# A change to a kernel

A Trainium2 kernel in raw Bass. Each change is traced through the code before it is run; then its result is given, and at the end why.

## The inputs

From the reference program:

~~~python
D_MODEL = 1024
BATCH = 1
SEQ = 256
DEPTH = 2
EPS = 1e-6
CONV_WIDTH = 4
LRU_WIDTH = D_MODEL // 2
LRU_BLOCKS = 8
LRU_BLOCK = LRU_WIDTH // LRU_BLOCKS
LRU_C = 8.0
ATT_HEAD_DIM = 64
ATT_Q_HEADS = (D_MODEL // 2) // ATT_HEAD_DIM
ATT_KV_HEADS = 2
ATT_GROUPS = ATT_Q_HEADS // ATT_KV_HEADS
ATT_Q_WIDTH = ATT_Q_HEADS * ATT_HEAD_DIM
ATT_KV_WIDTH = ATT_KV_HEADS * ATT_HEAD_DIM
WINDOW = 128
ROPE_THETA = 10000.0
EVEN_IN_COLS = 2 * LRU_WIDTH + ATT_Q_WIDTH + 2 * ATT_KV_WIDTH
EVEN_MIX_WIDTH = LRU_WIDTH + ATT_Q_WIDTH
D_FF_DENSE = 2816
GDN_HEADS = 8
GDN_HEAD_DIM = 128
GDN_WIDTH = GDN_HEADS * GDN_HEAD_DIM
GDN_CHUNK = 64
ODD_IN_COLS = 4 * GDN_WIDTH + 2 * GDN_HEADS
N_EXPERTS = 8
TOP_K = 2
D_FF_EXPERT = 3584
N_EVEN = (DEPTH + 1) // 2
N_ODD = DEPTH // 2
HEAD_DIM = 64
N_HEADS = D_MODEL // HEAD_DIM
HEADS_A = (N_HEADS * 3) // 8
HEADS_B = N_HEADS // 4
HEADS_C = N_HEADS - HEADS_A - HEADS_B
D_A = HEADS_A * HEAD_DIM
D_B = HEADS_B * HEAD_DIM
CONV_A_WIDTH = 31
def setup_inputs(seed=0):
    out = dict(first_inputs(seed))
    for name, value in second_inputs(seed + 1).items():
        if name != "x":
            out[name + "_2"] = value
    return out
def setup_inputs(seed=0):
    import zlib
    import numpy as np
    out = dict(_drawn_inputs(seed))
    spreads = {}
    factors = {'e_k_norm': 7.249}
    for name, (base, spread) in spreads.items():
        noise = np.random.default_rng([zlib.crc32(name.encode()), seed]).standard_normal(out[name].shape)
        drawn = base * np.exp(spread * noise) if base else spread * noise
        out[name] = jnp.asarray(drawn.astype(out[name].dtype))
    for name, factor in factors.items():
        out[name] = (out[name] * factor).astype(out[name].dtype)
    return out
~~~

## The kernel

This version passes the check below. Parts that the changes do not touch are left out, as marked.

~~~python
from contextlib import ExitStack
import numpy as np
import concourse.bass as bass
from concourse import mybir
F32 = mybir.dt.float32
F32R = mybir.dt.float32r
I32 = mybir.dt.int32
ALU = mybir.AluOpType
ACT = mybir.ActivationFunctionType
AX = mybir.AxisListType
P = 128
SEQ, D = 256, 1024
NT = SEQ // P
KT = D // P
HALF = 512
# ... lines 16 to 20 left out
HQ, HKV, DH = 8, 2, 64
# ... lines 22 to 25 left out
FU = 256
NU = DFF // FU
PIECE = KT * FU
GH = 8
NLEV = 7
NE, FE = 8, 3584
FC = 512
NC = FE // FC
# ... lines 34 to 75 left out
def place(nc, ctx, w):
    m = Place()
    def sb(name, width, dt=F32):
        return ctx.enter_context(nc.sbuf_tensor(name, [P, width], dt))
    def cut(t, at, *dims):
        n = 1
        for d in dims:
            n *= d
        ap = t[:, at:at + n]
        if len(dims) == 2:
            return ap.rearrange("p (a b) -> p a b", b=dims[1])
        if len(dims) == 3:
            return ap.rearrange("p (a b c) -> p a b c", b=dims[1], c=dims[2])
        return ap
    m.w = w
    m.sig = Signals(nc, ctx)
    m.ps = [ctx.enter_context(nc.psum_tensor(f"bank{i}", [P, HALF], F32)) for i in range(8)]
# ... lines 93 to 108 left out
    m.q_int = sb("q_int", 2, I32)
    with nc.sbuf_tensor("mslot3", [P, KT * HALF], F32) as mslot3, nc.sbuf_tensor("xn", [P, NT * D], F32) as xn, \
            nc.sbuf_tensor("xT", [P, KT * SEQ], F32) as xT:
        m.mslot.append(mslot3)
# ... lines 113 to 120 stand in the diff
    f0 = R - 3 * PIECE
    m.splits = {u: i for i, u in enumerate((1, 4, 6, 7, 9))}
    rows = m.xn.rearrange("p t d -> p (t d)")
    m.diag, m.scales = rows[:, 0:SEQ], rows[:, SEQ:2 * SEQ]
    m.fslot = [m.scr(f0 + i * PIECE, PIECE) for i in range(3)]
    m.whi = [sb(f"weights_hi{i}", PIECE, F32R) for i in range(3)]
    m.wlo = [sb(f"weights_lo{i}", PIECE, F32R) for i in range(3)]
# ... lines 128 to 133 stand in the diff
    pe.matmul(out, stationary[0], moving[1], start=False, stop=False)
    return pe.matmul(out, stationary[1], moving[0], start=False, stop=stop)
def mix_blocks(w):
    def cols(t, a, b):
# ... lines 138 to 159 left out
def block_used(eng, m, i):
    eng.wait_ge(m.sig[f"m_used{i % 4}"], i // 4 + 1)
def block_in(pe, m, i):
    pe.wait_ge(m.sig[f"m_in{i % 4}"], 16 * (i // 4 + 1))
def ffn_piece(kind, u):
    if isinstance(u, int) and u == 0 and kind != "down":
        return {"gate": 0, "up": 1}[kind]
    if isinstance(u, int) and u == NU - 1 and kind == "down":
        return 3 * NU - 1
    return 3 * u + {"gate": -1, "down": 3, "up": 1}[kind]
# ... lines 170 to 176 stand in the diff
    dn = w_down.rearrange("(k p) n -> p k n", p=P)
    inner = lambda i: m.fslot[i].rearrange("p (k f) -> p k f", k=KT)
    def free(kind, u):
        if isinstance(u, int) and u == 0:
            if v > 0:
                sp.wait_ge(s["f_lo"], 3 * NU * (v - 1) + ffn_piece(kind, NU - 1) + 1)
        elif isinstance(u, int):
            sp.wait_ge(s["f_lo"], 3 * NU * v + ffn_piece(kind, u - 1) + 1)
        elif kind == "down":
            sp.wait_ge(s["f_lo"], 3 * NU * v + 3 * u + 1)
        else:
            sp.wait_ge(s["f_lo"], 3 * NU * v + 3 * u - {"gate": 3, "up": 1}[kind])
    def gate(u):
        free("gate", u)
        sp.dma_start(inner(0), g[:, :, bass.ds(u * FU, FU)]).then_inc(s["f_gin"], 16)
    def up_(u):
        free("up", u)
        sp.dma_start(inner(1), up[:, :, bass.ds(u * FU, FU)]).then_inc(s["f_uin"], 16)
    def down(u):
        free("down", u)
# ... lines 197 to 202 stand in the diff
    up_(1)
    for u, block in enumerate(ahead, 1):
        gate(u + 1)
        down(u)
        load_block(sp, m, block)
        up_(u + 1)
    with sp.Fori(1 + len(ahead), NU - 1) as u:
        gate(u + 1)
        down(u)
        up_(u + 1)
    down(NU - 1)
def add_residual(dve, m, t, half, psum, scale=None):
    r = m.res[:, t, half * HALF:(half + 1) * HALF]
    if scale is None:
        last = dve.tensor_tensor(r, psum[:, :], r, ALU.add)
    else:
        last = dve.scalar_tensor_tensor(r, psum[:, :], scale, r, ALU.mult, ALU.add)
# ... lines 220 to 229 left out
    bank = k // 2 + {0: 0, AFTER_EXPERTS: 3}.get(u, 2)
# ... lines 231 to 240 left out
def norm_scale(dve, m, u, t):
# ... lines 242 to 244 left out
    cols = slice(0, D) if t == 0 else slice(0, HALF)
    dve.tensor_scalar(m.xn[:, t, cols], m.res[:, t, cols], m.rstd[t], None, ALU.mult).then_inc(m.sig["n_xn_d"], 1)
def ffn_entry_dve(dve, m, u, gain, v, scale):
    s = m.sig
    for k in range(KT):
        dve.wait_ge(s["n_xh"], KT // 2 * m.splits[u] + k // 2 + 1)
        dve.scalar_tensor_tensor(m.xl[:, k, :], turned(m, u, k),
                                 gain[:, k:k + 1], m.xh[:, k, :], ALU.mult, ALU.subtract).then_inc(s["n_xl"], 1)
# ... lines 253 to 258 left out
        last = dve.tensor_scalar(m.diag[:, t * P:(t + 1) * P], m.c["ident"], m.rstd[t], None, ALU.mult)
# ... lines 260 to 289 left out
    act.activation(m.part1, m.ss1a, ACT.Copy, scale=1.0 / D, bias=EPS)
# ... lines 291 to 307 left out
    act.activation(m.part1, m.ss1a, ACT.Copy, scale=1.0 / D, bias=EPS)
    for k in range(KT):
        act.wait_ge(s["n_tr"], rows_turned(m, u) + k // 2 + 1)
        last = act.activation(m.xh[:, k, :], turned(m, u, k), ACT.Copy, scale=gain[:, k:k + 1])
# ... lines 312 to 319 left out
def norm_act(act, m, u, gain):
# ... lines 321 to 323 left out
    act.activation(m.xn[:, 1, HALF:D], m.res[:, 1, HALF:D], ACT.Copy, scale=m.rstd[1]).then_inc(s["n_xn_a"], 1)
# ... lines 325 to 331 left out
def norm_pe(pe, m, u, t):
# ... lines 333 to 336 left out
    rows = m.res if raw else m.xn
# ... lines 338 to 347 left out
        last = pe.transpose(turned(m, u, k)[:, t * P:(t + 1) * P], rows[:, t, k * P:(k + 1) * P], m.c["ident"])
        if t == 1 and k % 2 == 1:
            last.then_inc(s["n_tr"], 1)
def xT_in(pe, m, u, k):
    n = scaled(m, u)
    side = "n_xT_d" if k // 2 % 2 == 0 else "n_xT_a"
    pe.wait_ge(m.sig[side], 4 * n + k // 4 * 2 + k % 2 + 1)
# ... lines 355 to 357 left out
        for half in range(2):
# ... lines 359 to 372 left out
    for half in range(2):
# ... lines 374 to 379 left out
    for half in range(2):
        block_used(dve, m, i + half)
        add_residual(dve, m, 1, half, m.ps[banks[2 + half]])
def ffn_pe(pe, m, v, u_in, u_out):
    s, at = m.sig, v * NU
    def parts(i, n):
        return [t[i][:, :].rearrange("p (k n) -> p k n", n=n) for t in (m.whi, m.wlo)]
    def split_in(kind, u, side="f_lo"):
        pe.wait_ge(s[side], 3 * at + ffn_piece(kind, u) + 1)
    def inner(kind, u, bank, done, arriving=False):
        hi, lo = parts(ffn_place(v, kind, u), FU)
        tiles = range(FU // P)
        cols = lambda j: slice(j * P, (j + 1) * P)
        def wide(j, k):
            both = m.x2[:, k].rearrange("p i t -> p (i t)")
            pe.matmul(m.ps[bank + j][:, :], hi[:, k, cols(j)], both, start=(k == 0), stop=False)
        def narrow(j):
            for k in range(KT):
                last = pe.matmul(m.ps[bank + j][:, 0:SEQ], lo[:, k, cols(j)], m.xh[:, k, :],
                                 start=False, stop=(k == KT - 1))
            last.then_inc(s[done], 1)
        if arriving:
            for k in range(KT):
                pe.wait_ge(s["n_xl"], KT * m.splits[u_in] + k + 1)
                for j in tiles:
                    wide(j, k)
            split_in(kind, u)
            for j in tiles:
                narrow(j)
            return
        for j in tiles:
            for k in range(KT):
                wide(j, k)
            if j == 0:
                split_in(kind, u)
            narrow(j)
# ... lines 416 to 425 left out
    def down_part(u, t, half, first, final):
        hi, lo = parts(ffn_place(v, "down", NU - 1 if final else None), D)
        hh, hl = ffn_hidden(m, last=final)
        cols, tok = slice(half * HALF, (half + 1) * HALF), slice(t * P, (t + 1) * P)
# ... lines 430 to 434 left out
    def down(u, first=False):
        split_in("down", u)
        pe.wait_ge(s["f_h"], u + at + 1)
        for t in range(NT):
            for half in range(2):
                last = down_part(u, t, half, first, False)
        last.then_inc(s["f_ddone"], 1)
# ... lines 442 to 446 left out
    down(0, first=True)
# ... lines 448 to 456 left out
    for t, half in ((0, 0), (0, 1), (1, 0)):
# ... lines 458 to 460 left out
    for half in range(2):
        down_part(NU - 1, 0, half, False, True).then_inc(s["f_out"], 1)
    for half in range(2):
        if half == 1:
            down_part(NU - 2, 1, half, False, False)
        last = down_part(NU - 1, 1, half, False, True)
# ... lines 467 to 472 left out
def ffn_hidden(m, last):
    if last:
        x2 = m.x2.rearrange("p k i t -> p (k i t)")
# ... lines 476 to 480 left out
    gate = 1 if v == SWAPPED else 0
# ... lines 482 to 505 left out
    dve.tensor_tensor(m.wlo[to][:, :], m.fslot[i], m.whi[to][:, :], ALU.subtract).then_inc(m.sig["f_lo"], 1)
# ... lines 507 to 509 left out
    halves = [slice(j * SEQ, (j + 1) * SEQ) for j in range(FU // P)]
# ... lines 511 to 513 left out
        for j, cols in enumerate(halves):
# ... lines 515 to 546 left out
    f.silu, f.h, f.glow, f.ulow = (flat[:, i * HALF:(i + 1) * HALF] for i in range(4))
# ... lines 548 to 552 left out
    halves = [slice(j * SEQ, (j + 1) * SEQ) for j in range(FU // P)]
    def gate(u):
        for j, cols in enumerate(halves):
# ... lines 556 to 563 left out
    def hidden(u, last=False):
        hh, hl = (flat(t) for t in ffn_hidden(m, last))
        for j, cols in enumerate(halves):
            dve.wait_ge(s["f_ucopy"], 2 * (u + at) + j + 1)
            dve.tensor_tensor(f.ulow[:, cols], m.ps[2 + j][:, 0:SEQ], f.ulow[:, cols], ALU.add)
        dve.drain().then_inc(s["f_usum"], 2)
        dve.wait_ge(s["f_silu"], u + at + 1)
        dve.tensor_tensor(f.h, f.ulow, f.silu, ALU.mult)
        dve.drain()
        if not last and not (v == 0 and isinstance(u, int) and u == 0):
            dve.wait_ge(s["f_ddone"], u + at)
        dve.tensor_copy(hh, f.h)
        dve.drain()
        dve.tensor_tensor(hl, f.h, hh, ALU.subtract).then_inc(s["f_h"], 1)
# ... lines 578 to 593 left out
    for half in range(2):
# ... lines 595 to 639 left out
    e.aa, e.th, e.hh = (m.scr(i * 1024, LT, SEQ) for i in range(4, 7))
# ... lines 641 to 662 left out
    for part in (range(KT // 2), range(KT // 2, KT)):
# ... lines 664 to 697 left out
        rows = slice((h % 2) * DH, (h % 2 + 1) * DH)
# ... lines 699 to 703 left out
        last = score(0, h, 4 + h % 2, (h // 2) * P)
    last.then_inc(s["e_sc"], 1)
    for h in range(HQ):
        last = score(1, h, (6, 2)[h // 4] + h % 2, (h // 2 % 2) * 2 * P)
# ... lines 708 to 713 left out
    for bank, name in ((0, "w_a"), (2, "w_i")):
# ... lines 715 to 720 left out
        last = pe.transpose(m.ps[6 + h // 4][:, (h % 4) * P:(h % 4 + 1) * P], e.p0[:, h, :], c["ident"])
# ... lines 722 to 746 left out
    def out(t, half, ks, start=False, stop=False):
# ... lines 748 to 753 left out
    for half in range(2):
        block_in(pe, m, B_EVEN + 4 + half)
        out(0, half, range(LT, KT), start=True)
    pe.wait_ge(s["e_dve"], E_DVE["od", 1])
    for half in range(2):
        out(1, half, range(LT, KT), start=True)
    pe.wait_ge(s["e_dve"], E_DVE["ylru", 1])
    for half in range(2):
        out(0, half, range(LT), stop=True).then_inc(s["o_done"], 1)
# ... lines 763 to 769 left out
    act.activation(e.lexp, e.lmag, ACT.Exp, scale=-1.0).then_inc(s["e_act"], 1)
# ... lines 771 to 785 left out
    for bank, out, bias, wait in ((0, e.rg, "b_a", 1), (2, e.gi, "b_i", 2)):
# ... lines 787 to 797 left out
    for i, bank in ((3, 0), (5, 2)):
# ... lines 799 to 855 left out
        last = dve.tensor_copy(e.kd[:, t].rearrange("p h (a d) -> p h a d", a=2), bc(k, 2, 2))
# ... lines 857 to 898 left out
        last = dve.scalar_tensor_tensor(p0[:, b], m.ps[4 + b][:, :].rearrange("p (a k) -> p a k", a=4), DH ** -0.5,
                                        bc(c["window"][:, P:2 * P], 1, 4), ALU.mult, ALU.add)
    last.then_inc(s["e_dve"], 1)
    lowest(0)
    for half in range(2):
# ... lines 904 to 945 left out
    o.S, o.tmp = pair(14336)
# ... lines 947 to 955 left out
    o.v.update(ssq=o.v["x"], sdq=o.v["neg"], f=o.v["mag"], rb=o.v["ex"], br=o.v["z"], kdf=o.v["z2"], f2=o.v["sp"])
# ... lines 957 to 960 left out
def heads4(bank):
    return bank[:, :].rearrange("p (h e) -> p h e", h=4)
# ... lines 963 to 965 left out
    bank = 0 if name in RING[0] else 1
    return bank, RING[bank].index(name)
def ring_free(pe, m, name):
    bank, n = ring(name)
# ... lines 970 to 973 left out
    bank, n = ring(name)
# ... lines 975 to 991 left out
    def project(name, parts=(0, 1)):
# ... lines 993 to 1005 left out
    def gate(n, parts=(0, 1)):
        t, half = n // 2, n % 2
        i = B_ODD + 6 + half
        for part in parts:
# ... lines 1010 to 1017 left out
    def turn(name, src, t, heads):
        bank = ring_free(pe, m, name)
        for h in heads:
            last = pe.transpose(bank[:, (h % 4) * P:(h % 4 + 1) * P], src[:, h, tok(t)], c["ident"])
        last.then_inc(filled(m, name), 1)
    for k in range(1, NLEV):
        last = pe.transpose(at(6 + (k - 1) // 4, k - 1), c["level"][:, k * P:(k + 1) * P], c["ident"])
# ... lines 1025 to 1143 left out
        last = pe.matmul(at(2 + h // 4, h), o.KD[:, h, :], o.U[0][:, h, :], start=True, stop=True)
# ... lines 1145 to 1149 left out
        last = pe.matmul(at(2 + h // 4, h), o.kT[:, h, tok(1)], o.S[:, h, :], start=True, stop=True)
# ... lines 1151 to 1153 left out
        last = pe.matmul(at(4 + h // 4, h), o.AT[0][:, h, :], o.U[0][:, h, :], start=True, stop=True)
# ... lines 1155 to 1174 left out
        last = pe.matmul(at(6 + h // 4, h), o.AT[1][:, h, :], o.U[1][:, h, :], start=False, stop=True)
# ... lines 1176 to 1178 left out
    for half in range(2):
# ... lines 1180 to 1189 left out
def odd_act(act, m):
# ... lines 1191 to 1201 left out
    def silu(name):
        n = PROJECTED.index(name)
        act.wait_ge(s["d_conv"], n + 1)
        x = {"K": o.kT, "V": o.vT, "Q": o.qT}[name[0]][:, 2 * (n % 4):2 * (n % 4) + 2, :]
        act.activation(x, x, ACT.Silu).then_inc(s["d_silu"], 1)
        if name[0] != "V":
            act.drain()
            act.activation(o.sq[:, 2 * (n % 4):2 * (n % 4) + 2, :], x, ACT.Square).then_inc(s["d_sq"], 1)
# ... lines 1210 to 1222 left out
        last = act.activation(o.qdT[:, 4 * g:4 * g + 4, :], heads4(m.ps[4 + g]), ACT.Exp)
# ... lines 1224 to 1239 left out
    def turned(i):
        a = i % 4
        act.wait_ge(s["d_Tp"], i + 1)
        act.activation(o.T[a // 2][:, a % 2 * 4:a % 2 * 4 + 4, :], heads4(m.ps[3]), ACT.Copy).then_inc(s["d_T"], 1)
    def gate(n):
        ring_full(act, m, f"G{n}")
        t, half = n // 2, n % 2
# ... lines 1247 to 1263 left out
        last = act.activation(o.S[:, 4 * g:4 * g + 4, :], heads4(m.ps[2 + g]), ACT.Copy)
# ... lines 1265 to 1279 left out
    def turned_out(t, bank):
        act.wait_ge(s["d_otr"], t + 1)
        act.activation(o.yT[:, 0:4, t * P:(t + 1) * P], heads4(m.ps[bank]), ACT.Copy).then_inc(s["d_ota"], 1)
# ... lines 1283 to 1289 left out
def odd_dve(dve, m):
# ... lines 1291 to 1296 left out
    def taps(name):
        n = PROJECTED.index(name)
        x = {"K": o.kT, "V": o.vT, "Q": o.qT}[name[0]]
        first = {"K": GH, "V": 2 * GH, "Q": 0}[name[0]] + 2 * (n % 4)
# ... lines 1301 to 1303 left out
    def conv(name, parts=(0, 1)):
# ... lines 1305 to 1322 left out
    dve.tensor_tensor(levels, levels, bc(c["ident"], 1, NLEV - 1), ALU.add)
# ... lines 1324 to 1351 left out
        dve.scalar_tensor_tensor(o.LT[t], o.dec[t], 1.0, bc(c["before"], 1, GH), ALU.min, ALU.mult)
# ... lines 1353 to 1373 left out
        dve.tensor_tensor(o.LT[t][:, four(g), :], o.LT[t][:, four(g), :], bc(c["ident"], 1, 4),
                          ALU.add).then_inc(s["d_L"], 1)
# ... lines 1376 to 1384 left out
        bank = ring_full(dve, m, f"TRK{g}")
# ... lines 1386 to 1389 left out
        bank = ring_full(dve, m, f"TRV{a}")
# ... lines 1391 to 1424 left out
        for half in range(2):
# ... lines 1426 to 1444 left out
    def turned_out(t, bank):
        dve.wait_ge(s["d_otr"], t + 1)
        dve.tensor_copy(o.yT[:, 4:8, t * P:(t + 1) * P], heads4(m.ps[bank + 1])).then_inc(s["d_otd"], 1)
    solution(0)
    bank = ring_full(dve, m, "SSQ")
# ... lines 1450 to 1465 left out
        last = dve.tensor_tensor(o.BV[1][:, four(g), :], o.BV[1][:, four(g), :], o.tmp[:, four(g), :], ALU.subtract)
# ... lines 1467 to 1488 left out
TURNED_LOGITS = 23600 - 3 * PIECE + D
def moe_mem(m):
# ... lines 1491 to 1504 stand in the diff
    at = [0]
    def tiny(n):
# ... lines 1507 to 1509 left out
    r.lg, r.sel1, r.sel2, r.sel, r.ahead, r.rk1 = (te(tiny(NT * NE)) for _ in range(6))
    r.m1, r.m2, r.ex, r.w1, r.w2 = (tiny(NT) for _ in range(5))
    pairs = lambda ap: ap.rearrange("p (t e f) -> p t e f", t=NT, e=NE)
# ... lines 1513 to 1515 left out
    r.most, r.over = tiny(1), tiny(1)
    r.rank = te(tiny(NT * STEPS))
    r.gates = te(tiny(NT * STEPS))
    return r
def moe_load(sp, m):
# ... lines 1521 to 1531 left out
    def piece(q, e, kind, c, begin=False):
# ... lines 1533 to 1538 left out
        for half in range(2):
# ... lines 1540 to 1553 left out
    def first(q, e, begin=False):
        piece(q, e, "gate", 0, begin)
        piece(q, e, "up", 0, begin)
        if begin:
            sp.wait_ge(s["d_ota"], 2)
            sp.wait_ge(s["d_otd"], 2)
# ... lines 1560 to 1574 stand in the diff
    router = m.s["router"].rearrange("p (k e) -> p k e", k=KT)
    for k in range(KT):
        xT_in(pe, m, 3, k)
        last = pe.matmul(m.ps[0][0:NE, 0:SEQ], router[:, k, :], m.xT[:, k, :], start=(k == 0), stop=(k == KT - 1))
    last.then_inc(s["r_lg"], 1)
    pe.wait_ge(s["r_lgTc"], 1)
    for t in range(NT):
# ... lines 1582 to 1602 stand in the diff
        for half in parts:
# ... lines 1604 to 1614 stand in the diff
        pe.wait_ge(s["r_h"], i + 2)
# ... lines 1616 to 1676 stand in the diff
            cols = slice(side * HALF, (side + 1) * HALF)
            for half, (hi, lo) in halves(q, "down", NC - 1, FC // P // 2):
                for j in range(FC // P // 2):
                    k = half * FC // P // 2 + j
                    last = split_product(pe, m.ps[3 + side][:, :], (r.hh_last[:, k, :], r.hl_last[:, k, :]),
                                         (hi[:, j, cols], lo[:, j, cols]), start=False, stop=k == FC // P - 1)
            last.then_inc(s["r_side"], 1)
    def last_back(q):
        for half in range(2):
# ... lines 1686 to 1712 stand in the diff
        number, place, slot, filled = moe_piece(kind, c)
        for half in halves:
# ... lines 1715 to 1726 stand in the diff
        act.activation(r.silu, m.ps[0][:, :], ACT.Silu).then_inc(s["r_silu"], 1)
# ... lines 1728 to 1739 stand in the diff
        hi(q, "down", c - 1, halves=(1,))
    def y_hi(q, last=False):
        if not last:
            act.wait_ge(s["r_used"], moe_used(q, "down", NC - 1))
        for side in range(2):
            if last:
# ... lines 1746 to 1780 stand in the diff
    ffn_hi(act, m, 1, "up", 0)
def moe_dve(dve, m):
    s, r, c = m.sig, moe_mem(m), m.c
    def lo(q, kind, ch, halves=(0, 1)):
        number, place, slot, _ = moe_piece(kind, ch)
        for half in halves:
            dve.wait_ge(s["r_hi"], q * PIECES + number + half + 1)
# ... lines 1788 to 1796 stand in the diff
        dve.wait_ge(s["r_silu"], q * NC + ch + 1)
        dve.tensor_tensor(r.h, r.silu, m.ps[1][:, :], ALU.mult).then_inc(s["r_h"], 1)
    def hidden_lo(i, hi=r.hh, out=r.hl):
        dve.wait_ge(s["r_hh"], i + 1)
        dve.tensor_tensor(out, heads4(m.ps[2]), hi, ALU.subtract).then_inc(s["r_hl"], 1)
    def chunk(q, ch, last=False):
        hidden(q, ch - 1)
        lo(q, "up", ch)
        lo(q, "down", ch - 1, halves=(0,))
        hidden_lo(q * NC + ch - 1)
        lo(q, "down", ch - 1, halves=(1,))
        if not last:
            lo(q, "gate", ch + 1)
    def y_lo(q):
        for side in range(2):
            cols = slice(side * HALF, (side + 1) * HALF)
            dve.wait_ge(s["r_yh"], 2 * q + side + 1)
            dve.tensor_tensor(r.yl[:, cols], m.ps[3 + side][:, :], r.yh[:, cols], ALU.subtract).then_inc(s["r_yl"], 1)
    def add(q, t, half, last=False):
        dve.wait_ge(s["r_scat"], 4 * q + (2 * half + t if last else 2 * t + half) + 1)
# ... lines 1817 to 1839 stand in the diff
    dve.tensor_tensor(r.earlier, bc(c["iota"][:, 0:NE], 1, NE), bc(c["iota"][:, 0:NE], 2, NE), ALU.is_lt)
    dve.wait_ge(s["r_lg"], 1)
    dve.tensor_copy(r.lgT[0:NE, :], m.ps[0][0:NE, 0:SEQ]).then_inc(s["r_lgTc"], 1)
# ... lines 1843 to 1852 left out
    dve.drain()
# ... lines 1854 to 1860 stand in the diff
    one, two = (r.above[:, :, i, :] for i in range(2))
    dve.tensor_tensor(one, r.sel1, r.lg, ALU.mult)
    dve.tensor_tensor(two, r.sel2, r.lg, ALU.mult)
    dve.drain()
# ... lines 1865 to 1871 stand in the diff
    dve.tensor_reduce(r.most, m.ps[1][:, 16:24], AX.X, ALU.max)
    dve.drain()
    for n in range(2):
        dve.tensor_scalar(r.rank[:, :, n * NE:(n + 1) * NE], r.rk1, -1.0 - n * P, None, ALU.add)
# ... lines 1876 to 1888 stand in the diff
    dve.reciprocal(r.w1, r.w2)
    dve.drain()
    dve.tensor_tensor(r.w2, r.ex, r.w1, ALU.mult)
# ... lines 1892 to 1895 left out
    for n in range(2):
        dve.tensor_tensor(r.gates[:, :, n * NE:(n + 1) * NE], r.sel1, r.sel2, ALU.add)
# ... lines 1898 to 1915 stand in the diff
    add(final, 1, 0, last=True)
    add(final, 0, 1, last=True).then_inc(s["n_res"], 2)
    add(final, 1, 1, last=True).then_inc(s["n_res"], 1)
# ... lines 1919 to 2012 left out
def second_act(act, m, l):
    s, c, base, p = m.sig, second_mem(m), B_SECOND + 8 * l, m.s2[l]
    block_used(act, m, base + 1)
    for i in range(2):
        src, dst = two_banks(m, 2, c.sg, i)
# ... lines 2018 to 2026 left out
    for i in range(2):
        src, part = two_banks(m, 6, c.ccs, i)
# ... lines 2029 to 2031 left out
    act.activation(c.mixT[:, AT:AT + 2, :], m.ps[5][:, :].rearrange("p (j t) -> p j t", j=2),
                   ACT.Copy).then_inc(s["c_ybT"], 1)
# ... lines 2034 to 2043 left out
def second_dve(dve, m, l):
# ... lines 2045 to 2050 left out
    for i in range(2):
        src, sg = two_banks(m, 0, c.sg, i)
# ... lines 2053 to 2055 left out
    for i in range(TAPS_A):
# ... lines 2057 to 2064 left out
        if i == 20:
# ... lines 2066 to 2072 left out
            for i in range(2):
                src, cc = two_banks(m, 0, c.ccs, i)
# ... lines 2075 to 2078 left out
        if i == 24:
            block_used(dve, m, base + 5)
            for i in range(2):
                src, z = two_banks(m, 2, c.zacc, i)
# ... lines 2083 to 2097 left out
    for t in range(NT):
        dve.tensor_scalar(c.xh[:, t, :], m.ps[2 + t][:, 0:DA], c.mv[2 + t][:, 0:1], c.r[:, 2 + t:3 + t],
                          ALU.subtract, ALU.mult).then_inc(s["c_xh"], 1)
# ... lines 2101 to 2151 left out
def build(nc, w, out):
    with ExitStack() as ctx:
# ... lines 2154 to 2159 left out
        def _(sp):
# ... lines 2161 to 2165 left out
            for part in (slice(0, KT // 2), slice(KT // 2, KT)):
                sp.dma_start(mblock(m, B_EVEN)[:, part, :], m.blocks[B_EVEN][0][:, part, :]).then_inc(
# ... lines 2168 to 2174 left out
                load_block(sp, m, i)
            ffn_load(sp, m, 0, w["e_ffn_w_gate"][0], w["e_ffn_w_up"][0], w["e_ffn_w_down"][0],
# ... lines 2177 to 2187 stand in the diff
                         ())
            sp.wait_ge(s["f_h"], 5 * NU)
            sp.dma_start(final_gain(m), w["final"]).then_inc(s["gains_in"], 16)
            to = out[0].rearrange("(t p) d -> p t d", p=P)
            for i, (t, at, end) in enumerate(((0, 0, D), (1, 0, HALF), (1, HALF, D))):
                sp.wait_ge(s["out_ready"], i + 1)
                sp.dma_start(to[:, t, at:end], m.xn[:, t, at:end]).then_inc(s["out_st"], 16)
# ... lines 2195 to 2249 left out
def constants():
# ... lines 2251 to 2255 left out
    turn = lambda a: a.astype(f).reshape(NT, P, half).transpose(1, 0, 2).reshape(P, NT * half)
# ... lines 2257 to 2260 left out
    parts = {
# ... lines 2262 to 2276 left out
def rows(a, times=1):
# ... lines 2278 to 2285 left out
def kernel(**inputs):
# ... lines 2287 to 2289 left out
    parts = {
# ... lines 2291 to 2306 left out
    for l in range(LAYERS2):
        parts = {
# ... lines 2309 to 2328 left out
~~~

## The check

Each version is built for the chip and then run in the instruction-level simulator with its race detector on. The run must end, and the outputs must be finite and agree with the reference within bounds. A version can fail by a data race, a semaphore race, a deadlock, NaN or inf, wrong values, a read of memory that it has not written, or a refusal by the build. The simulator fills memory that was never written with NaN and refuses most reads of bytes that still belong to an earlier tile.

## Change 1, to the kernel above

~~~diff
--- before.py
+++ after.py
@@ -113,8 +113,8 @@
         m.xn, m.xT = cut(xn, 0, NT, D), cut(xT, 0, KT, SEQ)
     sb("mslot3_rest", KT * HALF - NT * D)
     m.xnh, m.xnl = cut(sb("xn_hi", NT * D, F32R), 0, NT, D), cut(sb("xn_lo", NT * D, F32R), 0, NT, D)
-    sb("xT_rest", KT * SEQ - 2 * SEQ)
-    m.oh, m.ohT = sb("one_hot", SEQ, F32R)[:, :], sb("one_hot_T", SEQ, F32R)[:, :]
+    sb("xT_rest", KT * SEQ - 4 * SEQ)
+    m.oh, m.ohT = sb("one_hot", 2 * SEQ, F32R)[:, :], sb("one_hot_T", 2 * SEQ, F32R)[:, :]
     R = 23600
     with nc.sbuf_tensor("scratch", [P, R], F32) as scratch:
         m.scr = lambda at, *dims: cut(scratch, at, *dims)
@@ -128,6 +128,8 @@
     m.x2 = cut(sb("x_parts", KT * 2 * SEQ, F32R), 0, KT, 2, SEQ)
     m.xh, m.xl = m.x2[:, :, 0, :], m.x2[:, :, 1, :]
     m.hh, m.hl = sb("hidden_hi", HALF, F32R), sb("hidden_lo", HALF, F32R)
+    sb("scratch_rest", f0 + PIECE - 6 * PIECE - KT * 2 * SEQ - 2 * HALF)
+    m.xg = cut(sb("x_pair", 2 * PIECE, F32R), 0, 2, KT, 2 * P)
     return m
 def split_product(pe, out, stationary, moving, start, stop):
     pe.matmul(out, stationary[0], moving[0], start=start, stop=False)
@@ -170,7 +172,7 @@
 KINDS = {"gate": 0, "up": 1, "down": 2}
 SWAPPED = 3
 ROW_SCALE = 6
-def ffn_load(sp, m, v, w_gate, w_up, w_down, ahead):
+def ffn_load(sp, m, v, w_gate, w_up, w_down, ahead, last_expert=None):
     s = m.sig
     g = w_gate.rearrange("(k p) f -> p k f", p=P)
     up = w_up.rearrange("(k p) f -> p k f", p=P)
@@ -197,6 +199,8 @@
         sp.dma_start(m.fslot[2].rearrange("p (k n) -> p k n", n=D),
                      dn[:, bass.ds(u * (FU // P), FU // P), :]).then_inc(s["f_din"], 16)
     gate(0)
+    if last_expert is not None:
+        sp.wait_ge(s["r_hT"], last_expert * NC + NC)
     up_(0)
     gate(1)
     down(0)
@@ -1491,14 +1495,14 @@
     r = Place()
     flat = lambda t: t.rearrange("p k t -> p (k t)")
     x2 = m.x2.rearrange("p k i t -> p (k i t)")
-    r.xgh, r.xgl, r.yh, r.yl = (x2[:, i * KT * P:(i + 1) * KT * P] for i in range(4))
-    r.xgh, r.xgl = (t.rearrange("p (k t) -> p k t", k=KT) for t in (r.xgh, r.xgl))
+    r.yh, r.yl = (x2[:, (2 + i) * KT * P:(3 + i) * KT * P] for i in range(2))
+    r.xg = [m.xg[:, i] for i in range(2)]
     xT = flat(m.xT)
     r.silu, r.h = xT[:, 0:FC], xT[:, FC:2 * FC]
     r.oh = m.oh.rearrange("p (t s) -> p t s", t=NT)
-    r.oh32, r.ohT = r.oh.bitcast(F32), m.ohT
+    r.oh32, r.ohT = r.oh.bitcast(F32), m.ohT.rearrange("p (e t) -> p e t", e=2)
     r.hh, r.hl = (t[:, :].rearrange("p (j t) -> p j t", j=FC // P) for t in (m.hh, m.hl))
-    r.hh_last, r.hl_last = r.xgh[:, 0:FC // P, :], r.xgl[:, 0:FC // P, :]
+    r.hh_last, r.hl_last = (x2[:, i * FC:(i + 1) * FC].rearrange("p (j t) -> p j t", j=FC // P) for i in range(2))
     r.slot = [m.mslot[i // 2][:, i % 2 * PIECE:(i % 2 + 1) * PIECE] for i in range(SLOTS)]
     r.gain = m.fslot[0][:, 0:D]
     r.xnh, r.xnl = m.xnh, m.xnl
@@ -1560,15 +1564,18 @@
             sp.dma_start(r.gain, w["ln_ffn"][1:2, :].to_broadcast([P, D])).then_inc(s["gains_in"], 16)
         piece(q, e, "gate", 1, begin)
     first(0, 0, begin=True)
-    final = moe_last(sp, m)
+    pairs = moe_pairs(sp, m)
+    final = sp.snap(pairs * 2 + 1, min_val=NE - 1, max_val=2 * NE - 1)
     with sp.Fori(0, final) as q:
         e, after = sp.snap(q & (NE - 1), min_val=0, max_val=NE - 1), sp.snap((q + 1) & (NE - 1), min_val=0, max_val=NE - 1)
         rest(q, e)
         first(q + 1, after)
     rest(final, NE - 1)
-def moe_last(eng, m):
+    return final
+def moe_pairs(eng, m):
     eng.wait_ge(m.sig["r_q"], 1)
-    return eng.value_load(m.q_int[0:1, 0:1], min_val=NE - 1, max_val=2 * NE - 1)
+    return eng.value_load(m.q_int[0:1, 0:1], min_val=NE // 2 - 1, max_val=NE - 1)
+HI_BANKS, LO_BANKS = (5, 6, 7, 1), (2, 5, 6, 7)
 def moe_pe(pe, m):
     s, r, c = m.sig, moe_mem(m), m.c
     pe.drain().then_inc(s["r_used"], PE_AHEAD)
@@ -1582,21 +1589,26 @@
         last = pe.transpose(m.ps[1][:, 32 + t * NE:32 + (t + 1) * NE], r.lgT[0:NE, t * P:(t + 1) * P],
                             c["ident"][0:NE, 0:NE])
     last.then_inc(s["r_lg"], 1)
-    pe.wait_ge(s["r_sel"], 1)
+    pe.wait_ge(s["r_choice"], 1)
     pe.matmul(m.ps[1][:, 0:NE], c["before"], r.sel[:, 0, :], start=True, stop=True)
     pe.matmul(m.ps[1][:, NE:2 * NE], c["ones"], r.sel[:, 0, :], start=True, stop=False)
     pe.matmul(m.ps[1][:, NE:2 * NE], c["before"], r.sel[:, 1, :], start=False, stop=True)
     pe.matmul(m.ps[1][:, 16:24], c["ones"], r.sel[:, 0, :], start=True, stop=False)
     pe.matmul(m.ps[1][:, 16:24], c["ones"], r.sel[:, 1, :], start=False, stop=True).then_inc(s["r_rank"], 1)
-    def gather(n):
-        pe.wait_ge(s["r_oh"], n + 1)
-        for src, banks, there in ((r.xnh, (5, 6), "r_xnh"), (r.xnl, (7, 1), "r_xnl")):
-            if isinstance(n, int):
-                pe.wait_ge(s[there], 1)
-            for k in range(KT):
+    def gather(p, part):
+        first = isinstance(p, int)
+        if part == 0:
+            pe.wait_ge(s["r_oh"], p + 1)
+        if first:
+            pe.wait_ge(s[("r_xnh", "r_xnl")[part]], 1)
+        for i, bank in enumerate((HI_BANKS, LO_BANKS)[part]):
+            if part == 1 and i:
+                pe.wait_ge(s["r_xg"], i if first else p * 8 + i - 2)
+            for k in (2 * i, 2 * i + 1):
                 for t in range(NT):
-                    last = pe.matmul(m.ps[banks[k // 4]][:, (k % 4) * P:(k % 4 + 1) * P],
-                                     src[:, t, k * P:(k + 1) * P], r.oh[:, t, :], start=(t == 0), stop=(t == NT - 1))
+                    last = pe.matmul(m.ps[bank][:, (k % 2) * 2 * P:(k % 2 + 1) * 2 * P],
+                                     (r.xnh, r.xnl)[part][:, t, k * P:(k + 1) * P], r.oh[:, t, :],
+                                     start=(t == 0), stop=(t == NT - 1))
             last.then_inc(s["r_gath"], 1)
     def halves(q, kind, ch, k, parts=(0, 1)):
         number, place, _, _ = moe_piece(kind, ch)
@@ -1604,11 +1616,12 @@
             pe.wait_ge(s["r_lo"], q * PIECES + number + half + 1)
             i = (place + half) % PLACES
             yield half, [t[i][:, :].rearrange("p (k n) -> p k n", k=k) for t in (m.whi, m.wlo)]
-    def inner(q, bank, kind, ch):
+    def inner(q, side, bank, kind, ch):
+        mine = slice(side * P, (side + 1) * P)
         for half, (hi, lo) in halves(q, kind, ch, KT // 2):
             for j in range(KT // 2):
                 k = half * KT // 2 + j
-                last = split_product(pe, m.ps[bank][:, :], (r.xgh[:, k, :], r.xgl[:, k, :]),
+                last = split_product(pe, m.ps[bank][:, :], (r.xg[0][:, k, mine], r.xg[1][:, k, mine]),
                                      (hi[:, j, :], lo[:, j, :]), start=(k == 0), stop=(k == KT - 1))
             last.then_inc(s["r_used"], 1)
     def turn(i):
@@ -1616,61 +1629,78 @@
         for j in range(FC // P):
             last = pe.transpose(m.ps[2][:, j * P:(j + 1) * P], r.h[:, j * P:(j + 1) * P], c["ident"])
         last.then_inc(s["r_hT"], 1)
-    def down(q, ch, first=False, final=False, parts=(0, 1)):
+    def down(q, ch, first=False, final=False, parts=(0, 1), held=False):
         pe.wait_ge(s["r_hl"], q * NC + ch + 1)
+        hh, hl = (r.hh_last, r.hl_last) if held else (r.hh, r.hl)
         for half, (hi, lo) in halves(q, "down", ch, FC // P // 2, parts):
             for j in range(FC // P // 2):
                 k = half * FC // P // 2 + j
                 for side in range(2):
                     cols = slice(side * HALF, (side + 1) * HALF)
-                    last = split_product(pe, m.ps[3 + side][:, :], (r.hh[:, k, :], r.hl[:, k, :]),
+                    last = split_product(pe, m.ps[3 + side][:, :], (hh[:, k, :], hl[:, k, :]),
                                          (hi[:, j, cols], lo[:, j, cols]),
                                          start=first and k == 0, stop=final and k == FC // P - 1)
             last.then_inc(s["r_used"], 1)
-    def chunk(q, ch, first=False):
+    def chunk(q, side, ch, first=False):
         pe.wait_ge(s["r_silu"], q * NC + ch)
-        inner(q, 0, "gate", ch)
+        inner(q, side, 0, "gate", ch)
         if first:
             pe.wait_ge(s["r_add"], q + 1)
         turn(q * NC + ch - 1)
-        inner(q, 1, "up", ch)
+        inner(q, side, 1, "up", ch)
         down(q, ch - 1, first=first)
-    def begin(q):
-        pe.wait_ge(s["r_xg"], 2 * q + 2)
-        inner(q, 0, "gate", 0)
-    def bring_back(q, t):
+    def between(q, p, side):
+        if side == 1:
+            pe.wait_ge(s["r_xg"], p * 8 + 14)
+        inner(q + 1, 1 - side, 0, "gate", 0)
+        bring_back(q, p, side, 0)
+        inner(q + 1, 1 - side, 1, "up", 0)
+        bring_back(q, p, side, 1)
+    def bring_back(q, p, side, t):
         if t == 0:
-            pe.wait_ge(s["r_ohT"], q + 1)
+            pe.wait_ge(s["r_ohT"], p + 1)
             pe.wait_ge(s["r_yl"], 2 * q + 2)
         for half in range(2):
             bank, cols = m.ps[((5, 6), (7, 2))[t][half]], slice(half * HALF, (half + 1) * HALF)
-            pe.matmul(bank[:, :], r.ohT[:, t * P:(t + 1) * P], r.yh[:, cols], start=True, stop=False)
-            pe.matmul(bank[:, :], r.ohT[:, t * P:(t + 1) * P], r.yl[:, cols], start=False,
-                      stop=True).then_inc(s["r_scat"], 1)
-    def middle(q, gather_next):
-        chunk(q, 1, first=True)
-        for t in range(NT):
-            last = pe.transpose(m.ps[7][:, t * P:(t + 1) * P], r.oh32[:, t, :], c["ident"])
-        last.then_inc(s["r_ohTp"], 1)
-        if gather_next:
-            with pe.Fori(2, NC) as ch:
-                chunk(q, ch)
-            pe.wait_ge(s["r_silu"], q * NC + NC)
-            turn(q * NC + NC - 1)
-            pe.wait_ge(s["r_ohT"], q + 1)
-            gather(q + 1)
-            down(q, NC - 1, final=True)
-            return
-        with pe.Fori(2, NC - 1) as ch:
-            chunk(q, ch)
+            rows = r.ohT[:, side, t * P:(t + 1) * P]
+            pe.matmul(bank[:, :], rows, r.yh[:, cols], start=True, stop=False)
+            pe.matmul(bank[:, :], rows, r.yl[:, cols], start=False, stop=True).then_inc(s["r_scat"], 1)
+    def ending(q, side):
         pe.wait_ge(s["r_silu"], q * NC + NC - 1)
-        inner(q, 0, "gate", NC - 1)
+        inner(q, side, 0, "gate", NC - 1)
         turn(q * NC + NC - 2)
-        inner(q, 1, "up", NC - 1)
+        inner(q, side, 1, "up", NC - 1)
         down(q, NC - 2, parts=(0,))
         pe.wait_ge(s["r_silu"], q * NC + NC)
         turn(q * NC + NC - 1)
         down(q, NC - 2, parts=(1,))
+    def even(q, p):
+        chunk(q, 0, 1, first=True)
+        for e in range(2):
+            for t in range(NT):
+                last = pe.transpose(m.ps[7][:, (e * NT + t) * P:(e * NT + t + 1) * P], r.oh32[:, t, e * P:(e + 1) * P],
+                                    c["ident"])
+        last.then_inc(s["r_ohTp"], 1)
+        with pe.Fori(2, NC - 1) as ch:
+            chunk(q, 0, ch)
+        ending(q, 0)
+        down(q, NC - 1, final=True, held=True)
+    def odd(q, p):
+        chunk(q, 1, 1, first=True)
+        with pe.Fori(2, NC) as ch:
+            chunk(q, 1, ch)
+        pe.wait_ge(s["r_silu"], q * NC + NC)
+        turn(q * NC + NC - 1)
+        pe.wait_ge(s["r_ohT"], p + 1)
+        gather(p + 1, 0)
+        down(q, NC - 1, parts=(0,))
+        gather(p + 1, 1)
+        down(q, NC - 1, final=True, parts=(1,))
+    def odd_last(q):
+        chunk(q, 1, 1, first=True)
+        with pe.Fori(2, NC - 1) as ch:
+            chunk(q, 1, ch)
+        ending(q, 1)
     def last_down(q):
         pe.wait_ge(s["r_hl"], q * NC + NC)
         for side in range(2):
@@ -1686,27 +1716,32 @@
             pe.wait_ge(s["r_yl"], 2 * q + half + 1)
             cols = slice(half * HALF, (half + 1) * HALF)
             for t in range(NT):
-                bank = m.ps[((5, 6), (7, 2))[t][half]]
-                pe.matmul(bank[:, :], r.ohT[:, t * P:(t + 1) * P], r.yh[:, cols], start=True, stop=False)
-                pe.matmul(bank[:, :], r.ohT[:, t * P:(t + 1) * P], r.yl[:, cols], start=False,
-                          stop=True).then_inc(s["r_scat"], 1)
-    gather(0)
-    begin(0)
-    inner(0, 1, "up", 0)
-    final = moe_last(pe, m)
-    with pe.Fori(0, final) as q:
-        middle(q, True)
-        begin(q + 1)
-        bring_back(q, 0)
-        inner(q + 1, 1, "up", 0)
-        bring_back(q, 1)
-    middle(final, False)
-    pe.wait_ge(s["r_ohT"], final + 1)
-    last_down(final)
-    last_back(final)
+                bank, rows = m.ps[((5, 6), (7, 2))[t][half]], r.ohT[:, 1, t * P:(t + 1) * P]
+                pe.matmul(bank[:, :], rows, r.yh[:, cols], start=True, stop=False)
+                pe.matmul(bank[:, :], rows, r.yl[:, cols], start=False, stop=True).then_inc(s["r_scat"], 1)
+    for part in range(2):
+        gather(0, part)
+    pe.wait_ge(s["r_xg"], 6)
+    pe.wait_ge(s["r_xg0"], 2)
+    inner(0, 0, 0, "gate", 0)
+    inner(0, 0, 1, "up", 0)
+    pairs = moe_pairs(pe, m)
+    with pe.Fori(0, pairs) as p:
+        even(p * 2, p)
+        between(p * 2, p, 0)
+        odd(p * 2 + 1, p)
+        between(p * 2 + 1, p, 1)
+    even(pairs * 2, pairs)
+    between(pairs * 2, pairs, 0)
+    odd_last(pairs * 2 + 1)
+    pe.wait_ge(s["r_ohT"], pairs + 1)
+    last_down(pairs * 2 + 1)
+    last_back(pairs * 2 + 1)
     pe.drain().then_inc(s["r_end"], 1)
     norm_pe(pe, m, AFTER_EXPERTS, 0)
     norm_pe(pe, m, AFTER_EXPERTS, 1)
+def pair_of(bank):
+    return bank[:, :].rearrange("p (k s) -> p k s", k=2)
 def moe_act(act, m):
     s, r = m.sig, moe_mem(m)
     def hi(q, kind, c, halves=(0, 1)):
@@ -1715,12 +1750,11 @@
             act.wait_ge(s[f"r_in{slot + half}"], (q * NC + filled + 1) * 16)
             act.wait_ge(s["r_used"], q * PIECES + number + half + 1)
             act.activation(m.whi[(place + half) % PLACES][:, :], r.slot[slot + half], ACT.Copy).then_inc(s["r_hi"], 1)
-    def gathered(n):
-        for i, (out, banks) in enumerate(((r.xgh, (5, 6)), (r.xgl, (7, 1)))):
-            act.wait_ge(s["r_gath"], 2 * n + i + 1)
-            for g in range(2):
-                last = act.activation(out[:, 4 * g:4 * g + 4, :], heads4(m.ps[banks[g]]), ACT.Copy)
-            last.then_inc(s["r_xg"], 1)
+    def gathered(p, part, which=range(4)):
+        for i in which:
+            act.wait_ge(s["r_gath"], p * 8 + 4 * part + i + 1)
+            act.activation(r.xg[part][:, 2 * i:2 * i + 2, :], pair_of(m.ps[(HI_BANKS, LO_BANKS)[part][i]]),
+                           ACT.Copy).then_inc(s["r_xg"], 1)
     def silu(q, c):
         act.wait_ge(s["r_used"], moe_used(q, "gate", c))
         act.wait_ge(s["r_h"], q * NC + c + 1)
@@ -1728,12 +1762,12 @@
     def hidden_hi(i, out=r.hh):
         act.wait_ge(s["r_hT"], i + 1)
         act.activation(out, heads4(m.ps[2]), ACT.Copy).then_inc(s["r_hh"], 1)
-    def chunk(q, c, copy_rows=False):
+    def chunk(q, c, p=None):
         hi(q, "gate", c)
         hi(q, "up", c)
-        if copy_rows:
-            act.wait_ge(s["r_ohTp"], q + 1)
-            act.activation(r.ohT, m.ps[7][:, 0:SEQ], ACT.Copy).then_inc(s["r_ohT"], 1)
+        if p is not None:
+            act.wait_ge(s["r_ohTp"], p + 1)
+            act.activation(r.ohT, pair_of(m.ps[7]), ACT.Copy).then_inc(s["r_ohT"], 1)
         hi(q, "down", c - 1, halves=(0,))
         hidden_hi(q * NC + c - 1)
         silu(q, c)
@@ -1746,35 +1780,51 @@
                 act.wait_ge(s["r_side"], side + 1)
             act.activation(r.yh[:, side * HALF:(side + 1) * HALF], m.ps[3 + side][:, :],
                            ACT.Copy).then_inc(s["r_yh"], 1)
-    def middle(q):
+    def even(q, p):
         chunk(q, 1)
-        chunk(q, 2, copy_rows=True)
+        chunk(q, 2, p)
         with act.Fori(3, NC) as c:
             chunk(q, c)
-    hi(0, "gate", 0)
-    act.wait_ge(s["r_xn"], 1)
-    act.activation(r.xnh, m.xn, ACT.Copy).then_inc(s["r_xnh"], 1)
-    act.wait_ge(s["r_e"], 1)
-    act.activation(r.ex, r.ex, ACT.Exp).then_inc(s["r_ed"], 1)
-    hi(0, "up", 0, halves=(0,))
-    gathered(0)
-    hi(0, "up", 0, halves=(1,))
-    silu(0, 0)
-    final = moe_last(act, m)
-    with act.Fori(0, final) as q:
-        middle(q)
+        last_hidden(q)
+        hi(q + 1, "gate", 0)
+        y_hi(q)
+        hi(q + 1, "up", 0)
+        silu(q + 1, 0)
+    def last_hidden(q):
+        hi(q, "down", NC - 1, halves=(0,))
+        hidden_hi(q * NC + NC - 1, r.hh_last)
+        hi(q, "down", NC - 1, halves=(1,))
+    def odd(q, p):
+        with act.Fori(1, NC) as c:
+            chunk(q, c)
         hi(q, "down", NC - 1)
         hidden_hi(q * NC + NC - 1)
         hi(q + 1, "gate", 0, halves=(0,))
-        gathered(q + 1)
+        gathered(p + 1, 0)
+        gathered(p + 1, 1)
         hi(q + 1, "gate", 0, halves=(1,))
         y_hi(q)
         hi(q + 1, "up", 0)
         silu(q + 1, 0)
-    middle(final)
-    hi(final, "down", NC - 1, halves=(0,))
-    hidden_hi(final * NC + NC - 1, r.hh_last)
-    hi(final, "down", NC - 1, halves=(1,))
+    hi(0, "gate", 0)
+    act.wait_ge(s["r_xn"], 1)
+    act.activation(r.xnh, m.xn, ACT.Copy).then_inc(s["r_xnh"], 1)
+    act.wait_ge(s["r_choice"], 2)
+    act.activation(r.ex, r.ex, ACT.Exp).then_inc(s["r_ed"], 1)
+    hi(0, "up", 0, halves=(0,))
+    gathered(0, 0)
+    gathered(0, 1, (0, 1))
+    hi(0, "up", 0, halves=(1,))
+    silu(0, 0)
+    pairs = moe_pairs(act, m)
+    with act.Fori(0, pairs) as p:
+        even(p * 2, p)
+        odd(p * 2 + 1, p)
+    even(pairs * 2, pairs)
+    final = pairs * 2 + 1
+    with act.Fori(1, NC) as c:
+        chunk(final, c)
+    last_hidden(final)
     act.wait_ge(s["r_used"], moe_used(final, "down", NC - 2))
     ffn_hi(act, m, 1, "gate", 0)
     y_hi(final, last=True)
@@ -1788,9 +1838,11 @@
             i = (place + half) % PLACES
             dve.tensor_tensor(m.wlo[i][:, :], r.slot[slot + half], m.whi[i][:, :],
                               ALU.subtract).then_inc(s["r_lo"], 1)
-    def one_hot(n):
+    def one_hot(p):
         for t in range(NT):
-            dve.tensor_scalar(r.oh[:, t, :], c["iota"], r.rank[:, t, bass.ds(n, 1)], None, ALU.is_equal)
+            for e in range(2):
+                dve.tensor_scalar(r.oh[:, t, e * P:(e + 1) * P], c["iota"], r.rank[:, t, bass.ds(p * 2 + e, 1)], None,
+                                  ALU.is_equal)
         dve.drain().then_inc(s["r_oh"], 1)
     def hidden(q, ch):
         dve.wait_ge(s["r_used"], moe_used(q, "up", ch))
@@ -1817,23 +1869,36 @@
         x = m.res[:, t, half * HALF:(half + 1) * HALF]
         return dve.scalar_tensor_tensor(x, m.ps[((5, 6), (7, 2))[t][half]][:, :], r.gates[:, t, bass.ds(q, 1)], x,
                                         ALU.mult, ALU.add)
-    def middle(q, more):
+    def last_hidden(q):
+        lo(q, "down", NC - 1, halves=(0,))
+        hidden_lo(q * NC + NC - 1, r.hh_last, r.hl_last)
+        lo(q, "down", NC - 1, halves=(1,))
+    def even(q, p, more):
         chunk(q, 1)
         chunk(q, 2)
         if more:
-            dve.wait_ge(s["r_ohTp"], q + 1)
-            one_hot(q + 1)
+            dve.wait_ge(s["r_ohTp"], p + 1)
+            one_hot(p + 1)
         with dve.Fori(3, NC - 1) as ch:
             chunk(q, ch)
         chunk(q, NC - 1, last=True)
         hidden(q, NC - 1)
-        if more:
-            lo(q, "down", NC - 1)
-            hidden_lo(q * NC + NC - 1)
-        else:
-            lo(q, "down", NC - 1, halves=(0,))
-            hidden_lo(q * NC + NC - 1, r.hh_last, r.hl_last)
-            lo(q, "down", NC - 1, halves=(1,))
+        last_hidden(q)
+        following(q)
+    def odd(q):
+        with dve.Fori(1, NC - 1) as ch:
+            chunk(q, ch)
+        chunk(q, NC - 1, last=True)
+        hidden(q, NC - 1)
+    def following(q):
+        lo(q + 1, "gate", 0)
+        y_lo(q)
+        lo(q + 1, "up", 0)
+        add(q, 0, 0)
+        add(q, 0, 1)
+        lo(q + 1, "gate", 1)
+        add(q, 1, 1)
+        add(q, 1, 0).then_inc(s["r_add"], 1)
     dve.wait_ge(s["gains_in"], 32)
     dve.wait_ge(s["n_tr"], rows_turned(m, 3) + 4)
     dve.tensor_tensor(m.xn, m.xn, bc(r.gain, 1, NT), ALU.mult).then_inc(s["r_xn"], 1)
@@ -1854,7 +1919,7 @@
     dve.tensor_reduce(r.ahead, r.above, AX.X, ALU.add)
     dve.drain()
     dve.tensor_scalar(r.sel, r.ahead, 2.0, None, ALU.is_lt)
-    dve.drain().then_inc(s["r_sel"], 1)
+    dve.drain().then_inc(s["r_choice"], 1)
     dve.tensor_scalar(r.sel1, r.ahead, 0.0, None, ALU.is_equal)
     dve.tensor_scalar(r.sel2, r.ahead, 1.0, None, ALU.is_equal)
     dve.drain()
@@ -1865,7 +1930,7 @@
     dve.tensor_reduce(r.m1, one, AX.X, ALU.add)
     dve.tensor_reduce(r.m2, two, AX.X, ALU.add)
     dve.drain()
-    dve.tensor_tensor(r.ex, r.m2, r.m1, ALU.subtract).then_inc(s["r_e"], 1)
+    dve.tensor_tensor(r.ex, r.m2, r.m1, ALU.subtract).then_inc(s["r_choice"], 1)
     dve.wait_ge(s["r_rank"], 1)
     dve.scalar_tensor_tensor(r.rk1, m.ps[1][:, 0:NT * NE].rearrange("p (t e) -> p t e", t=NT), 1.0, r.sel,
                              ALU.add, ALU.mult)
@@ -1876,13 +1941,16 @@
     dve.tensor_scalar(r.over, r.most, float(P), None, ALU.is_gt)
     dve.drain()
     one_hot(0)
-    dve.tensor_scalar(m.q_int[:, 0:1], r.over, float(NE), float(NE - 1), ALU.mult, ALU.add)
+    dve.tensor_scalar(m.q_int[:, 0:1], r.over, float(NE // 2), float(NE // 2 - 1), ALU.mult, ALU.add)
     dve.drain().then_inc(s["r_q"], 1)
     dve.drain().then_inc(s["r_h"], 1)
     dve.drain().then_inc(s["r_add"], 1)
     dve.wait_ge(s["r_xnh"], 1)
     dve.tensor_tensor(r.xnl, m.xn, r.xnh, ALU.subtract).then_inc(s["r_xnl"], 1)
     lo(0, "gate", 0)
+    for i in (2, 3):
+        dve.wait_ge(s["r_gath"], 4 + i + 1)
+        dve.tensor_copy(r.xg[1][:, 2 * i:2 * i + 2, :], pair_of(m.ps[LO_BANKS[i]])).then_inc(s["r_xg0"], 1)
     dve.wait_ge(s["r_ed"], 1)
     dve.tensor_scalar(r.w2, r.ex, 1.0, None, ALU.add)
     dve.drain()
@@ -1898,18 +1966,17 @@
     dve.drain()
     lo(0, "up", 0)
     lo(0, "gate", 1)
-    final = moe_last(dve, m)
-    with dve.Fori(0, final) as q:
-        middle(q, True)
-        lo(q + 1, "gate", 0)
-        y_lo(q)
-        lo(q + 1, "up", 0)
-        add(q, 0, 0)
-        add(q, 0, 1)
-        lo(q + 1, "gate", 1)
-        add(q, 1, 1)
-        add(q, 1, 0).then_inc(s["r_add"], 1)
-    middle(final, False)
+    pairs = moe_pairs(dve, m)
+    with dve.Fori(0, pairs) as p:
+        even(p * 2, p, True)
+        odd(p * 2 + 1)
+        lo(p * 2 + 1, "down", NC - 1)
+        hidden_lo((p * 2 + 1) * NC + NC - 1)
+        following(p * 2 + 1)
+    even(pairs * 2, pairs, False)
+    final = pairs * 2 + 1
+    odd(final)
+    last_hidden(final)
     ffn_lo(dve, m, 1, "gate", 0)
     y_lo(final)
     add(final, 0, 0, last=True)
@@ -2177,11 +2244,11 @@
                      range(B_ODD, B_ODD + 4))
             for i in range(B_ODD + 4, B_SECOND):
                 load_block(sp, m, i)
-            moe_load(sp, m)
+            last_expert = moe_load(sp, m)
             for l in range(LAYERS2):
                 first = B_SECOND + 8 * l
                 ffn_load(sp, m, 1 + 2 * l, w["ffn1_w_gate_2"][l], w["ffn1_w_up_2"][l], w["ffn1_w_down_2"][l],
-                         range(first, first + 4))
+                         range(first, first + 4), last_expert if l == 0 else None)
                 for i in range(first + 4, first + 8):
                     load_block(sp, m, i)
                 ffn_load(sp, m, 2 + 2 * l, w["ffn2_w_gate_2"][l], w["ffn2_w_up_2"][l], w["ffn2_w_down_2"][l],
~~~

### Trace

1. Hunks in order.
- `place`: `one_hot`, `one_hot_T` grow to 512 words; `scratch_rest` and `x_pair` are added.
- `ffn_load`: wait on `r_hT` before `up_(0)`.
- `moe_mem`: `r.xg`, `yh`/`yl`, `hh_last`/`hl_last`, `ohT` views.
- `moe_load`, `moe_pairs`: loop count in expert pairs.
- `moe_pe`: gather of 256 slots for two experts, banks `HI_BANKS` (5,6,7,1) and `LO_BANKS` (2,5,6,7); `even`, `odd`, `between`, `ending`.
- `moe_act`, `moe_dve`: matching evacuations, `r_xg`, new `r_xg0`; `r_sel` and `r_e` become `r_choice`.
- `build`: passes `last_expert`.

2. Space. xT has 2048 words; the filler is 2048-1024 = 1024, then 512+512. `silu` and `h` take xT words 0..1023, so the one-hots at 1024..2047 do not meet them. In scratch, `whi`+`wlo` take 12288, `x_parts` 4096, hidden 1024: 17408. `f0` = 23600-6144 = 17456. The filler is 17456+2048-17408 = 2096, so `x_pair` covers 19504..23599, exactly `fslot[1]` and `fslot[2]`, ending at R. There is no growth at the peak.

3. What else lives in those bytes? `r.gain` and TURNED_LOGITS (f0+1024) are in `fslot[0]`. The base of `tiny` is in left-out lines. `r.gates` is read until the last `add`, while the earlier `up_(0)` and `down(0)` DMAs could run before that, so `fslot` is an unlikely home for it. xT words 1024..1535 cannot be excluded from the printed text; no fault can be rested on it.

4. Can ACT write `xg` over live bytes of the odd layer? `gathered` waits `r_gath`; the gather waits `r_oh`, which follows `dve.drain()` after all earlier DVE work, and PE's older matmuls complete in program order, as the Trainium skill says (TensorE page). ACT's own odd-layer writes there are covered by the increments that DVE waited for before `r_oh`. Closed.

5. FFN reload over `xg`. `sp.wait_ge(s["r_hT"], last_expert * NC + NC)` with final = 7: 56. `turn(i)` brings `r_hT` to i+1, so 56 is `turn(55)`, after `inner(q, side, 1, "up", NC - 1)`. All `xg` reads are over. `down(0)` into `fslot[2]` is behind the same wait on SP. Does the wait block the expert loads? `rest(final, NE - 1)` was issued before it. No cycle.

6. Gather shapes. Stationary [128 tokens, 128 rows], moving `r.oh[:, t, :]` [128, 256]; two k per bank give 512 columns. The start of the second k clears bits after the first k's two matmuls have ended, so no open group is harmed. `pair_of` gives [P,2,256], matching `r.xg[part][:, 2*i:2*i+2, :]`.

7. First gather counts. `r_gath` goes 1..8. ACT evacuates HI 0..3 and LO 0,1: `r_xg` = 6. DVE takes LO 2,3 at `r_gath` 7 and 8: `r_xg0` = 2. PE waits 6 and 2. LO i=1 reuses bank 5 after `r_xg` 1, i=2 bank 6 after 2, i=3 bank 7 after 3: each is the HI evacuation of that bank. LO 0 uses bank 2, last a norm bank read for xT; `xT_in` waited for all k. Bank 1 held ranks, read before `r_oh`. Closed.

8. Start cycle? ACT, before `gathered`, needs `r_choice` 2, which DVE gives before waiting `r_rank`; `hi(0,"up",0,halves=(0,))` is the third piece and uses the initial `r_used` credit. DVE does `r_xnl` before its wait on `r_gath`, and `lo(0,"gate",0)` needs only ACT's opening copies. PE needs `r_xg` 3 from ACT, which depends only on HI. No cycle. Both `r_choice` increments come from DVE in order, so waits for 1 and 2 are unambiguous; `r_xg` is raised only by ACT, `r_xg0` only by DVE.

9. Later pairs, p'=1: part 1 waits 8+i-2: 7, 8, 9, and the count after HI 0 is 6+1 = 7. `between(side=1)` with p=0 waits 14 = 6+8. For p'=7: 56+i-2, against 6+48+i. Agree.

10. Banks in `odd`. HI 3 into bank 1: `turn(q*NC+NC-1)` waited `r_h` i+2, so DVE has read the last up product. Banks 5, 6, 7: `chunk(..., first=True)` waited `r_add` q+1, so the previous expert's adds are done; the one-hot transposes in 7 are released by `r_ohT` p+1. Bank 2: `down(q, NC - 1, parts=(0,))` waits `r_hl`, after both hidden readers. The next gate and up in banks 0, 1 and `bring_back` in 5, 6, 7 follow `r_xg` 14. Closed.

11. Deadlock in `odd`: ACT does `hi(down 6)`, `hidden_hi`, `hi(q+1 gate, half 0)`, then gathers. If the initial credit is three places, as the opening implies, that gate half needs down NC-2 half 1, used in chunk 6. HI gather needs no ACT after the turn; DVE supplies `r_hl` from `r_hi` and `r_hh`; then LO follows HI evacuations. Progress holds. `one_hot(p+1)` came in the even half.

12. `even`: `ending` still reads `hh` for chunk NC-2 after `turn(NC-1)`. ACT and DVE write `hh_last`, `hl_last` (x2 words 0..1023), and PE reads them by `held=True`. `yh`, `yl` are words 2048..4095. The following chunk writes `hh` after a later `r_hT`, hence after those reads. Does `following` load everything the odd expert expects? It does gate 0, up 0, gate 1; `odd` starts at chunk 1 with gate 2. DVE in the pair's odd half then does `lo(down 6)`, `hidden_lo`, `following`. ACT `y_hi` waits down's use. Closed.

13. One-hot lifetime. `one_hot(p+1)` waits `r_ohTp` p+1, after gather(p) and the four transposes. `ohT` is refilled one pair later, after PE's `bring_back` of the odd expert, since the transposes follow it in PE order. Layout: column (e*NT+t)*P equals `[e, t]`; `bring_back` takes `side`. Rank column is 2p+e.

14. Bounds. `q_int` = 3 or 3+4 = 7; final = 7 or 15, inside 16 steps. Even tail is 6 or 14, odd tail 7 or 15. `odd_last` ends with `ending`, then `last_down` on `hh_last`, which `last_hidden(final)` fills on both engines.

15. Operand rules: the DVE copy has one PSUM input and writes 4-byte data to SBUF; no GpSimd or DMA touches PSUM; semaphore names go two out, two in.

16. No fault is found. The riskiest access is the reload of `fslot[1]` over `x_pair`, closed by `sp.wait_ge(s["r_hT"], last_expert * NC + NC)`; the remaining doubt is the unseen `tiny` base. The forecast is a pass.

Verdict before the run: it passes the check (chance of passing: 82 in 100).

### Result

The version passed the check. It also gave the right result on a Trainium2 chip.

## Why change 1 passed

A near version failed with a data race:

~~~text
RaceCondition: Single-core race (core 0)
WRITE(scratch) without proper synchronization with prior op READ(x_pair) which is PE instruction #6358, but this WRITE is only synchronized with PE instructions through #6344. The current op is SDMA packets on HWDGE queue of SP (qSPDynamicHW) engines 0,1,2,3,4,5,6,7,8,9,10,11,12,13,14,15 (#395 on engine 0).
Prior Instruction I-4145 :  PE Matmult out=[dt.float32@bank0_set:[[512, 128], [1, 512]]] in=[dt.float32r@weights_lo1_set:[[2048, 128], [1, 512]], dt.float32r@x_pair_set+128:[[4096, 128], [1, 128]]] start_tensor_calc=False stop_tensor_calc=False tile_size=(128, 128) tile_position=(0, 0) 
[cut]
~~~

From that version to this one:

~~~diff
--- before.py
+++ after.py
@@ -173,5 +173,5 @@
 SWAPPED = 3
 ROW_SCALE = 6
-def ffn_load(sp, m, v, w_gate, w_up, w_down, ahead):
+def ffn_load(sp, m, v, w_gate, w_up, w_down, ahead, last_expert=None):
     s = m.sig
     g = w_gate.rearrange("(k p) f -> p k f", p=P)
@@ -200,4 +200,6 @@
                      dn[:, bass.ds(u * (FU // P), FU // P), :]).then_inc(s["f_din"], 16)
     gate(0)
+    if last_expert is not None:
+        sp.wait_ge(s["r_hT"], last_expert * NC + NC)
     up_(0)
     gate(1)
@@ -1570,4 +1572,5 @@
         first(q + 1, after)
     rest(final, NE - 1)
+    return final
 def moe_pairs(eng, m):
     eng.wait_ge(m.sig["r_q"], 1)
@@ -2242,9 +2245,9 @@
             for i in range(B_ODD + 4, B_SECOND):
                 load_block(sp, m, i)
-            moe_load(sp, m)
+            last_expert = moe_load(sp, m)
             for l in range(LAYERS2):
                 first = B_SECOND + 8 * l
                 ffn_load(sp, m, 1 + 2 * l, w["ffn1_w_gate_2"][l], w["ffn1_w_up_2"][l], w["ffn1_w_down_2"][l],
-                         range(first, first + 4))
+                         range(first, first + 4), last_expert if l == 0 else None)
                 for i in range(first + 4, first + 8):
                     load_block(sp, m, i)
~~~

The riskiest spot is the first FFN's loads after the experts. `x_pair` starts at scratch word 19504, the start of `m.fslot[1]`, and its 4096 words fill `m.fslot[1]` and `m.fslot[2]`. PE reads those words through `r.xg` until the last expert's `"up", NC - 1` product. `free("up", 0)` with v = 1 waits only for an `f_lo` count of the earlier FFN, so it does not order `up_(0)` against those reads.

In the near version nothing else did. The message gives a READ of `x_pair_set+128` into bank 0 with `weights_lo1`: the hi half, k = 0, side 1, thus a gate product of an odd expert. The write is an SP DMA to `scratch`. It is likely `up_(0)`, because word 128 lies in `m.fslot[1]`; the message does not name the line.

The added `sp.wait_ge(s["r_hT"], last_expert * NC + NC)` waits for 7 * 7 + 7 = 56 (112 when final is 15). `turn` raises that count after the last `inner` in PE order, and the Trainium skill states that matmuls complete in program order. `down(0)` sits behind it on SP. `return final` supplies the run-time index, and only `l == 0` passes it. That ordering rule follows from the code and that skill page; the message shows its absence.

The correct chip result is reported separately from the simulator pass.

The trace in hindsight. The forecast was right. Step 5 decided it: it named the reload over `xg`, recounted the wait as 56, put `turn(55)` after the last `inner`, and saw `down(0)` behind the same wait. The near version's race confirms step 2's overlap of `x_pair` with `fslot`. 

Step 3 left the `tiny` base open; the pass leaves no fault there for this run. Steps 8 and 11 rested on the initial credit `PE_AHEAD`, whose value is left out, and step 7 partly on left-out norm lines. The run ended without deadlock or race, which settles these for the tested input; whether that run took 3 or 7 as the pair count is not shown.

To carry over. When a new buffer is laid over load slots that a later phase refills, check that the first refill waits for the buffer's last reader, not only for the slot's former readers. With a run-time trip count and a semaphore that rises on every trip, compute that wait from the actual last index.
